# A change to a kernel

A Trainium2 kernel in raw Bass. Each change is traced through the code before it is run; then its result is given, and at the end why.

## The inputs

From the reference program:

~~~python
D_MODEL = 1024
BATCH = 1
SEQ = 256
DEPTH = 1
DEC_BATCH = 1
DEC_SEQ = 1024
PAST_LEN = 128
HEAD_DIM = 64
A_HEADS = 8
A_KV_HEADS = 2
A_GROUP = A_HEADS // A_KV_HEADS
B_HEADS = 8
B_KV_HEADS = 2
B_GROUP = B_HEADS // B_KV_HEADS
A_WIDTH = A_HEADS * HEAD_DIM
B_WIDTH = B_HEADS * HEAD_DIM
KV_A_WIDTH = A_KV_HEADS * HEAD_DIM
KV_B_WIDTH = B_KV_HEADS * HEAD_DIM
Q_BLOCK = 128
WINDOW = 128
GRID_W = 64
ROPE_THETA = 10000.0
AXIS_DIM = HEAD_DIM // 2
N_BUCKETS = 32
MAX_DISTANCE = 128
N_EXPERTS = 16
CAPACITY_FACTOR = 2
D_FF = 2048
N_MOD = 6
EPS = 1e-6
NEG_INF = -1e30
SPLIT_POINTS = (
    A_WIDTH,
    A_WIDTH + KV_A_WIDTH,
    A_WIDTH + 2 * KV_A_WIDTH,
    A_WIDTH + 2 * KV_A_WIDTH + B_WIDTH,
    A_WIDTH + 2 * KV_A_WIDTH + B_WIDTH + KV_B_WIDTH,
    A_WIDTH + 2 * KV_A_WIDTH + B_WIDTH + 2 * KV_B_WIDTH,
    A_WIDTH + 2 * KV_A_WIDTH + B_WIDTH + 2 * KV_B_WIDTH + D_MODEL,
)
IN_COLS = A_WIDTH + 2 * KV_A_WIDTH + B_WIDTH + 2 * KV_B_WIDTH + 2 * D_MODEL
def setup_inputs(seed: int = 0) -> dict:
    key = jax.random.key(seed)
    ks = jax.random.split(key, 24)
    def nrm(k, shape, scale):
        return jax.random.normal(k, shape, jnp.float32) * scale
    def gain(k, shape):
        return 1.0 + 0.02 * jax.random.normal(k, shape, jnp.float32)
    return {
        "x_prompt": nrm(ks[0], (BATCH, SEQ, D_MODEL), 1.0),
        "x_sample": nrm(ks[1], (DEC_BATCH, DEC_SEQ, D_MODEL), 1.0),
        "c_prompt": nrm(ks[2], (BATCH, D_MODEL), 1.0),
        "c_sample": nrm(ks[3], (DEC_BATCH, D_MODEL), 1.0),
        "w_ada": nrm(ks[4], (DEPTH, D_MODEL, N_MOD * D_MODEL), 0.5 * D_MODEL ** -0.5),
        "b_ada": nrm(ks[5], (DEPTH, N_MOD * D_MODEL), 0.01),
        "norm1_g": gain(ks[6], (DEPTH, D_MODEL)),
        "w_in": nrm(ks[7], (DEPTH, D_MODEL, IN_COLS), D_MODEL ** -0.5),
        "q_norm_g": gain(ks[8], (DEPTH, HEAD_DIM)),
        "k_norm_g": gain(ks[9], (DEPTH, HEAD_DIM)),
        "sink": nrm(ks[10], (DEPTH, B_HEADS), 0.5),
        "w_branch_a": nrm(ks[11], (DEPTH, A_WIDTH, D_MODEL), A_WIDTH ** -0.5),
        "w_branch_b": nrm(ks[12], (DEPTH, B_WIDTH, D_MODEL), B_WIDTH ** -0.5),
        "w_out": nrm(ks[13], (DEPTH, D_MODEL, D_MODEL), D_MODEL ** -0.5),
        "norm2_g": gain(ks[14], (DEPTH, D_MODEL)),
        "w_router": nrm(ks[15], (DEPTH, D_MODEL, N_EXPERTS), D_MODEL ** -0.5),
        "w_e_gate": nrm(ks[16], (DEPTH, N_EXPERTS, D_MODEL, D_FF), D_MODEL ** -0.5),
        "w_e_up": nrm(ks[17], (DEPTH, N_EXPERTS, D_MODEL, D_FF), D_MODEL ** -0.5),
        "w_e_down": nrm(ks[18], (DEPTH, N_EXPERTS, D_FF, D_MODEL), D_FF ** -0.5),
        "rel_bias": nrm(ks[19], (N_BUCKETS, B_HEADS), 0.5),
        "norm_f_g": gain(ks[20], (D_MODEL,)),
    }
def setup_inputs(seed=0):
    import zlib
    import numpy as np
    out = dict(_drawn_inputs(seed))
    spreads = {}
    factors = {'b_ada': 8.0,
     'norm1_g': 8.0,
     'q_norm_g': 8.0,
     'k_norm_g': 8.0,
     'sink': 8.0,
     'norm2_g': 8.0,
     'rel_bias': 5.213,
     'norm_f_g': 2.952}
    for name, (base, spread) in spreads.items():
        noise = np.random.default_rng([zlib.crc32(name.encode()), seed]).standard_normal(out[name].shape)
        drawn = base * np.exp(spread * noise) if base else spread * noise
        out[name] = jnp.asarray(drawn.astype(out[name].dtype))
    for name, factor in factors.items():
        out[name] = (out[name] * factor).astype(out[name].dtype)
    return out
~~~

## The kernel

This version passes the check below. Parts that the changes do not touch are left out, as marked.

~~~python
from contextlib import ExitStack
import numpy as np
import concourse.bass as bass
from concourse import mybir
F32 = mybir.dt.float32
BF16 = mybir.dt.bfloat16
U32 = mybir.dt.uint32
ALU = mybir.AluOpType
ACT = mybir.ActivationFunctionType
AX = mybir.AxisListType
P = 128
D = 1024
KD = D // P
SEQ, DEC = 256, 1024
TOK = SEQ + DEC
NT = TOK // P
PT_TILES = SEQ // P
HD = 64
NPAIR = 4
QKV = 1536
# ... lines 21 to 31 left out
CH = 4096
# ... lines 33 to 39 left out
    return tuple(np.ascontiguousarray(x.reshape(8, P, HD).transpose(1, 0, 2)) for x in (c, s))
# ... lines 41 to 55 left out
def attention_items():
    items = []
    for br in (0, 1):
        for lo, hi in ((0, PT_TILES), (PT_TILES, NT)):
            for qt in range(lo, hi):
                kts = list(range(lo, hi)) if br == 0 else list(range(max(lo, qt - 1), min(hi, qt + 2)))
# ... lines 62 to 65 left out
def plan_steps(items):
# ... lines 67 to 69 left out
    for t in range(NT):
        s.append(("G", t))
        if t + 2 < NT:
            s.append(("X", t + 2))
        if t >= 1:
            s.append(("Q", t - 1))
        s.append(("N", t))
# ... lines 77 to 137 stand in the diff
            s.append(("RT", t - 2))
        if 0 <= t - 3 < NT:
            s.append(("AT", t - 3))
        if t == 6:
            s.append(("K", 0))
        if t < NT:
# ... lines 144 to 158 left out
def encoder(nc, x_p, x_s, c_p, c_s, w_ada, b_ada, n1g, w_in, qg, kg, sink, w_ba, w_bb, w_out, n2g, w_router,
            w_gate, w_up, w_down, rel_bias, nfg, rope_c, rope_s, onehot, y_p, y_s):
    items = attention_items()
    NI = len(items)
    steps = plan_steps(items)
    jobs = [j for s in steps for j in t_jobs(s, items)]
    job_at = {j: n for n, j in enumerate(jobs)}
# ... lines 166 to 168 left out
    win_v = w_in[0].rearrange("(k p) n -> p k n", p=P)
    wout_v = w_out[0].rearrange("(k p) n -> p k n", p=P)
    wbr_v = [w[0].rearrange("(v j p) n -> v p j n", v=2, j=NPAIR) for w in (w_ba, w_bb)]
# ... lines 172 to 178 left out
    with ExitStack() as ctx:
        def sb(name, shape, dt=F32):
            return ctx.enter_context(nc.sbuf_tensor(name, shape, dt))
        def sem(name):
            return ctx.enter_context(nc.semaphore(name))
        arena = sb("arena", [P, 50816])
        def at(o, *dims):
            n = int(np.prod(dims))
            v = arena[:, o:o + n]
            if len(dims) == 2:
                v = v.rearrange("p (a b) -> p a b", a=dims[0])
            if len(dims) == 3:
                v = v.rearrange("p (a b c) -> p a b c", a=dims[0], b=dims[1])
            if len(dims) == 4:
                v = v.rearrange("p (a b c d) -> p a b c d", a=dims[0], b=dims[1], c=dims[2])
            return v
        def half_words(o, *dims):
            v = arena[:, o:o + int(np.prod(dims)) // 2].bitcast(BF16)
            if len(dims) == 2:
                return v.rearrange("p (a b) -> p a b", a=dims[0])
            return v.rearrange("p (a b c) -> p a b c", a=dims[0], b=dims[1])
# ... lines 200 to 209 stand in the diff
        oneh = at(24600, RELW)[0:33]
        xt = at(R4, 2, D)
        xn = at(R4 + 2048, 2, D)
        raw = at(R4 + 4096, QKV)
        rawB = raw[:, 768:1280].rearrange("p (j v d) -> p j v d", j=NPAIR, v=2)
        sq = at(R4 + 5632, 10, HD)
        t2 = at(R4 + 6272, 10, HD)
# ... lines 217 to 239 stand in the diff
        h2T = [at(18432, KD, P), at(46592, KD, P)]
        affS = at(47616, DEC)[0:NE]
        stage = [0, CH, 2 * CH]
        split = [(3 + n) * CH for n in range(6)]
        B = 9 * CH
        hidT = [half_words(B + 2560 * n, 2, KF, SLOTS) for n in range(2)]
# ... lines 246 to 256 left out
        ident = sb("ident", [P, P])
        ones = sb("ones", [P, P])
# ... lines 259 to 263 left out
        A2 = sb("A2", [P, KD, 2])
# ... lines 265 to 271 left out
        den = sb("den", [P, 3, 8])
        rinv = sb("rinv", [P, 2, 8])
# ... lines 274 to 290 left out
        ps = ctx.enter_context(nc.psum_tensor("ps", [P, 8, 512], F32))
# ... lines 292 to 299 left out
        t_done = sem("t_done")
# ... lines 301 to 305 left out
        ssq = sem("ssq")
        rms_in, rms_sqrt = sem("rms_in"), sem("rms_sqrt")
        xn_ready = sem("xn_ready")
        g_done, g_free = sem("g_done"), [sem(f"g_free{n}") for n in range(5)]
# ... lines 310 to 318 stand in the diff
        wos_hi, wos_ready = sem("wos_hi"), sem("wos_ready")
        out_done, out_free = sem("out_done"), sem("out_free")
        xo_in = [sem("xo_in0"), sem("xo_in1")]
# ... lines 322 to 345 left out
        def split_half(slot, a):
            parts = half_words(split[slot], 2, CH)
# ... lines 348 to 359 left out
        DOWN = (1, 0, 2, 3)
        xe_groups = [(0, 3), (3, 6), (6, 8)]
        n_exp = lambda i, hh: 2 * i + hh + 1
        first_b = next(i for i, x in enumerate(items) if x[0] == 1)
        def window(i):
            qt, kts = items[i][2:]
# ... lines 366 to 368 left out
        def probs(i, hh):
            if items[i][0] == 0:
                return Pb[:, i % 2, hh, 0:len(items[i][3]) * P]
            return PbB[:, i % 4, hh, slice(*window(i)[0])]
        def piece(i, n):
# ... lines 374 to 379 stand in the diff
        def _(sp):
            rows = [(0, 8, c_p[0].rearrange("(r p) -> r p", p=P)), (8, 8, c_s[0].rearrange("(r p) -> r p", p=P)),
                    (16, 48, b_ada[0].rearrange("(r p) -> r p", p=P)),
                    (64, 8, n1g[0].rearrange("(r p) -> r p", p=P)), (72, 8, n2g[0].rearrange("(r p) -> r p", p=P))]
            for r, n, src in rows:
                sp.dma_start(vec[r:r + n, :], src).then_inc(small_in, 16)
# ... lines 386 to 389 left out
            for c in range(4):
                sp.dma_start(at(ada_slot[c], KD, 512), ada_v[:, :, c * 512:(c + 1) * 512]).then_inc(ada_in[c], 16)
# ... lines 392 to 398 left out
            for k in range(3):
                a, b = [(0, 3), (3, 6), (6, 8)][k]
                sp.dma_start(wr[:, a:b, :], w_router[0].rearrange("(k p) e -> p k e", p=P)[:, a:b, :])\
# ... lines 402 to 407 stand in the diff
            for t in range(2, NT):
                sp.wait_ge(xn_ready, t - 1)
                sp.dma_start(xt[:, t % 2], token_rows(x_d, t)).then_inc(x_in[t % 2], 16)
            sp.wait_ge(g_done, 3 * NT)
            for c in range(4, 6):
                sp.dma_start(at(ada_slot[c], KD, 512), ada_v[:, :, c * 512:(c + 1) * 512]).then_inc(ada_in[4 + c % 2], 16)
            sp.wait_ge(bias_out, 16)
# ... lines 415 to 438 stand in the diff
                kind, q = c % 3, c // 3
                if kind < 2:
                    src = (w_gate, w_up)[kind][0, d + 1].rearrange("(k p) n -> p k n", p=P)[:, :, q * 512:(q + 1) * 512]
                    sp.dma_start(at(stage[kind], KD, 512), src).then_inc(w_ld[kind], 16)
                else:
                    load_down(d, q, 2)
            def load_down(e, q, kind):
                src = w_down[0, e].rearrange("(k p) n -> p k n", p=P)[:, 4 * DOWN[q]:4 * DOWN[q] + 4, :]
                sp.dma_start(at(stage[kind], 4, D), src).then_inc(w_ld[kind], 16)
# ... lines 448 to 487 left out
            sp.wait_ge(y_out, 16 * NT)
        @block.gpsimd
        def _(gp):
            gp.memset(ident[:], 0.0).then_inc(const, 1)
            gp.memset(sel[:], 0.0).then_inc(const, 1)
            gp.memset(ones[:], 1.0).then_inc(const, 1)
            gp.memset(cS[:], 0.0).then_inc(const, 1)
            gp.wait_ge(const, 4)
            gp.affine_select(out=ident[:], in_=ident[:], compare_op=ALU.not_equal, fill=1.0, base=0,
                             pattern=[[-1, P]], channel_multiplier=1).then_inc(const, 1)
            for q in range(4):
                gp.affine_select(out=sel[:], in_=sel[:], compare_op=ALU.not_equal, fill=1.0, base=-32 * q,
                                 pattern=[[-1, 2]], channel_multiplier=1).then_inc(const, 1)
# ... lines 501 to 506 stand in the diff
                    gp.wait_ge(mm_ready, n + 1)
                    tmp = sig[:, n % 2, 0, 0:w]
                    cols = slice(s[2] * 512, s[2] * 512 + w)
                    gp.tensor_tensor(tmp, tmp, sig[:, n % 2, 1, 0:w], ALU.add).then_inc(msum, 1)
                    gp.wait_ge(msum, n + 1)
                    gp.tensor_tensor(mergedS[:, s[1], cols], tmp, ones[:, 0:1].to_broadcast([P, w]), ALU.mult).then_inc(mhigh, 1)
                    gp.wait_ge(mhigh, n + 1)
                    gp.tensor_tensor(mergedS[:, KD + s[1], cols], tmp, mergedS[:, s[1], cols], ALU.subtract)\
                        .then_inc(merged_ready, 1)
# ... lines 516 to 527 left out
            def split_rows(mods, highs, n, par):
                d0, d1 = xe_groups[n]
                src = xe32[:, (3 * par + n) % 2, 0:d1 - d0]
# ... lines 531 to 536 left out
            def split_hidden(e, p, highs, par):
                f = 2 * p
                src = hid32[:, f % 4:f % 4 + 2]
# ... lines 540 to 597 left out
        def _(ac):
            def job(s, n=0):
                j = job_at[(s, n)]
                ac.wait_ge(t_done, j + 1)
                return ps[:, bank_of(j)], t_free[j % 3]
# ... lines 603 to 614 left out
            for s in steps:
                k = s[0]
                if k == "vec":
                    b, free = job(s)
# ... lines 619 to 622 left out
                if k == "br":
                    b, free = job(s)
                    ac.activation(brow[:, s[1], :], b[:, 0:RELW], ACT.Copy).then_inc(brow_ready, 1)
                if k == "AR":
                    c = s[1]
                    b, free = job(s)
# ... lines 629 to 667 left out
                if k == "Q":
                    t = s[1]
                    for br in range(2):
# ... lines 671 to 676 stand in the diff
                    w = len(kts) * P
                    for hh in range(2):
                        ac.wait_ge(nm_ready, 2 * i + hh + 1)
                        if br == 0:
                            p_ = probs(i, hh)
                            src = ps[:, 2 * hh:2 * hh + 2].rearrange("p a b -> p (a b)")[:, 0:w]
                        else:
                            p_ = src = PbB[:, i % 4, hh, slice(*window(i)[1])]
                        ac.activation(p_, src, ACT.Exp, bias=nm[:, i % 4, hh:hh + 1],
                                      accum_out=den[:, i // NPAIR % 3, 2 * j + hh:2 * j + hh + 1]).then_inc(e_done, 1)
                if k == "TE" and not piece_vec(*s[1:]):
                    i, n = s[1:]
                    hh, a = piece(i, n)
# ... lines 690 to 714 stand in the diff
                if k == "GT":
                    n = s[1]
                    b, free = job(s)
                    if n < 4:
                        ins = ac.activation(gt1b[:, n // 2, (n % 2) * 512:(n % 2) * 512 + 512], b, ACT.Copy)
                    elif n < 6:
# ... lines 721 to 725 left out
                    ins.then_inc(gt_ready, 1)
                if k == "K" and s[1] == 1:
                    for b in range(2):
                        ac.wait_ge(x1_out[b], 16 * (NT // 2))
# ... lines 730 to 794 left out
        def _(ve):
            count = [0]
            def link(ins):
                count[0] += 1
                ins.then_inc(chain, 1)
                ve.wait_ge(chain, count[0])
            def job(s, n=0):
                j = job_at[(s, n)]
                ve.wait_ge(t_done, j + 1)
                return ps[:, bank_of(j)], t_free[j % 3]
# ... lines 805 to 843 left out
            for s in steps:
# ... lines 845 to 913 left out
                if k == "Q":
# ... lines 915 to 917 left out
                    b, free = job(s, 2)
# ... lines 919 to 926 left out
                if k == "MX":
                    i = s[1]
                    br, j, qt, kts = items[i]
                    w = len(kts) * P
                    if br == 0:
                        for hh in range(2):
                            ve.wait_ge(s_done, 2 * i + hh + 1)
                            src = ps[:, 2 * hh:2 * hh + 2].rearrange("p a b -> p (a b)")[:, 0:w]
                            ve.tensor_reduce(nm[:, i % 4, hh:hh + 1], src, AX.X, ALU.max, negate=True).then_inc(nm_ready, 1)
                    else:
# ... lines 937 to 939 left out
                        ve.wait_ge(t_done, job_at[(("T", old, n_parts(items[old]) - 1), 0)] + 1)
                        ve.wait_ge(s_done, 2 * i + 2)
# ... lines 942 to 944 left out
                        ve.tensor_tensor(p_, ps[:, 2 * (i % 2):2 * (i % 2) + 2, cols], both, ALU.add).then_inc(b_done, 1)
                        ve.wait_ge(b_done, n_add(i))
                        ve.tensor_reduce(nm[:, i % 4], p_, AX.X, ALU.max, negate=True).then_inc(nm_ready, 2)
                if k == "TE" and piece_vec(*s[1:]):
                    i, n = s[1:]
                    hh, a = piece(i, n)
                    b, free = job(("T", i, n))
# ... lines 952 to 982 stand in the diff
                    w = half_words(mws[m % 2], 2, MW)
                    ve.tensor_tensor(w[:, 1], at(mw, MW), w[:, 0], ALU.subtract).then_inc(ws_done, 1)
                if k == "WO":
                    h = s[1]
                    for q in range(2):
                        a = slice(2048 * q, 2048 * q + 2048)
                        ve.wait_ge(wos_hi, 2 * h + q + 1)
                        ve.tensor_tensor(wos[h][:, 1, a], wo[h].rearrange("p k n -> p (k n)")[:, a], wos[h][:, 0, a],
                                         ALU.subtract).then_inc(wos_ready, 1)
                if k == "GT":
                    n = s[1]
                    if n % 4 >= 2:
                        ve.wait_ge(t_done, job_at[(("GT", n - 2), 0)] + 1)
# ... lines 996 to 1000 left out
                if k == "M":
                    n = s[1] * 3 + s[2]
                    w = 256 if s[2] == 2 else 512
                    for b in range(2):
                        ve.wait_ge(sig_ready, 2 * n + 2)
                        x = sig[:, n % 2, b, 0:w]
                        ins = ve.tensor_tensor(x, x, ps[:, 4 * (n % 2) + 2 + b, 0:w], ALU.mult)
                    ins.then_inc(mm_ready, 1)
# ... lines 1009 to 1014 stand in the diff
                        ve.wait_ge(x1_out[t % 2], 16 * (t // 2))
                    o = ps[:, 2 * (t % 2):2 * (t % 2) + 2].rearrange("p a b -> p (a b)")
                    ve.tensor_tensor(x1[:, t % 2], o, gt1b[:, g], ALU.mult).then_inc(out_free, 1)
                    ve.wait_ge(out_free, t + 1)
                    ve.tensor_tensor(x1[:, t % 2], x1[:, t % 2], xo[:, t % 2], ALU.add).then_inc(x1_ready, 1)
                    norm_in(NT + t)
                    ve.tensor_scalar(xn2[:, t % 2], x1[:, t % 2], rs[:, t % 2, 3:4], None, ALU.mult).then_inc(xn2_ready, 1)
# ... lines 1022 to 1024 left out
                if k == "RT":
                    t = s[1]
                    ve.wait_ge(r_done, t + 1)
                    ve.tensor_reduce(rst[:, t % 2, 0:1], ps[:, 4, 0:NE], AX.X, ALU.max, negate=True).then_inc(rmax, 1)
# ... lines 1029 to 1031 left out
                if k == "AT":
                    t = s[1]
                    b, free = job(s)
# ... lines 1035 to 1042 left out
                if k == "I":
                    for n, (dst, c) in enumerate(((idx[0], CAP_P), (idx4, P), (gv[0], P), (idx[1], CAP_S), (gv[1], CAP_S))):
                        b, free = job(s, n)
# ... lines 1046 to 1108 left out
            for t in range(NT):
                ve.wait_ge(f_ss, t + 1)
                ve.tensor_scalar(rs[:, t % 2, 5:6], rs[:, t % 2, 4:5], 1.0 / D, EPS, ALU.mult, ALU.add).then_inc(f_v, 1)
                ve.wait_ge(f_sq, t + 1)
                link(ve.reciprocal(rs[:, t % 2, 7:8], rs[:, t % 2, 6:7]))
                ve.scalar_tensor_tensor(out=finy[:, t], in0=fin[:, t], scalar=rs[:, t % 2, 7:8], in1=nfb,
                                        op0=ALU.mult, op1=ALU.mult).then_inc(y_ready, 1)
        @block.tensor
        def _(pe):
            freed = {}
            uses = [0, 0, 0]
            for n, (s, _) in enumerate(jobs):
                if s[0] == "br":
                    freed[n] = (brow_ready, s[1] + 1)
                elif s[0] == "AR":
                    freed[n] = (modrow_ready, s[1] + 1)
                elif s[0] == "AC":
# ... lines 1126 to 1131 stand in the diff
                    uses[n % 3] += 1
                    freed[n] = (t_free[n % 3], uses[n % 3])
            def bank(s, n=0):
                j = job_at[(s, n)]
                if j >= 3:
                    pe.wait_ge(*freed[j - 3])
                return ps[:, bank_of(j)]
            def split_product(out, w, x, start, stop):
                w_hi, w_lo = w
                x_hi, x_lo = x
                pe.matmul(out, w_hi, x_hi, start=start, stop=False)
                pe.matmul(out, w_hi, x_lo, start=False, stop=False)
                return pe.matmul(out, w_lo, x_hi, start=False, stop=stop)
# ... lines 1145 to 1148 left out
            for s in steps:
# ... lines 1150 to 1163 left out
                if k == "AR":
# ... lines 1165 to 1170 left out
                    for kk in range(KD):
                        q = kk % 4
                        ins = pe.matmul(b[32 * q:32 * q + 32, :], cS[:, kk, :], wv[:, kk, :], start=(kk < 4), stop=(kk >= 4),
                                        tile_position=(0, 32 * q))
                    ins.then_inc(t_done, 1)
                if k == "AC":
# ... lines 1177 to 1181 left out
                    for q in range(4):
                        ins = pe.matmul(b[:, 2 * q:2 * q + 2], mr[:, q * P:(q + 1) * P], sel[:], start=(q == 0), stop=True,
                                        skip_group_check=True)
                    ins.then_inc(t_done, 1)
                if k in ("X", "X2"):
                    t = s[1]
                    pe.wait_ge(xn_ready if k == "X" else xn2_ready, t + 1)
                    src = (xn if k == "X" else xn2)[:, t % 2]
                    for half in range(2):
                        b = bank(s, half)
                        for q in range(4):
                            kk = half * 4 + q
# ... lines 1194 to 1225 left out
                if k == "S":
                    i = s[1]
                    br, j, qt, kts = items[i]
# ... lines 1229 to 1244 left out
                    else:
# ... lines 1246 to 1248 left out
                        for hh in range(2):
                            r = slice(64 * hh, 64 * hh + 64)
                            pe.matmul(ps[:, 2 * (i % 2) + hh, slice(*window(i)[0])], qT[r, br, j, qt * P:(qt + 1) * P],
                                      kT[r, br, k0:k0 + w], start=True, stop=True, tile_position=(64 * hh, 0))\
                                .then_inc(s_done, 1)
                if k == "T":
                    i, n = s[1:]
                    hh, a = piece(i, n)
                    pe.wait_ge(e_done, 2 * i + hh + 1)
# ... lines 1258 to 1260 left out
                    ins.then_inc(t_done, 1)
                if k == "PV":
                    i = s[1]
                    br, j, qt, kts = items[i]
                    for n in range(n_parts(items[i])):
# ... lines 1266 to 1285 stand in the diff
                        ins = pe.matmul(b[:, q * P:(q + 1) * P], ones[:], dg[:, s[1] % 2, q, :], start=(q == 0), stop=True,
                                        skip_group_check=True)
                    ins.then_inc(t_done, 1)
                if k == "M":
                    m, c = s[1], s[2]
# ... lines 1291 to 1303 stand in the diff
                    for b in range(2):
                        wg = [half_words(o + KD * P // 2 * b, KD, P) for o in part]
                        for kk in range(KD):
# ... lines 1307 to 1312 stand in the diff
                        for kk in range(NPAIR):
                            ins = split_product(out, [x[:, kk, :] for x in wb],
                                                [oT[:, NPAIR * b + kk, 4 * c:4 * c + w // P, q * P:(q + 1) * P]
                                                 for q in range(2)], kk == 0, kk == NPAIR - 1)
                    ins.then_inc(m_done, 1)
# ... lines 1318 to 1332 stand in the diff
                if k == "RT":
                    t = s[1]
                    jx = job_at[(("X2", t), 1)]
                    pe.wait_ge(*freed[jx])
                    pe.wait_ge(*freed[jx - 1])
# ... lines 1338 to 1385 left out
            def down(q, slot, par):
# ... lines 1387 to 1393 left out
                for kf in range(4):
                    x_hi, x_lo = [hidT[par][:, n, 4 * DOWN[q] + kf, CAP_S:SLOTS] for n in range(2)]
                    for n, x in ((0, x_hi), (0, x_lo), (1, x_hi)):
                        for g in range(4):
                            ins = pe.matmul(ps[32 * g:32 * g + 32, 5, 0:256], x, wv[n][:, kf, 256 * g:256 * g + 256],
                                            start=q + kf == 0 and x is x_hi and n == 0, stop=q == 3 and kf == 3 and n == 1,
                                            tile_position=(0, 32 * g))
# ... lines 1401 to 1432 left out
            expert_tensor(NE - 1, 1, "last")
# ... lines 1434 to 1441 left out
def kernel(**inputs):
# ... lines 1443 to 1447 left out
    for name, a in [(n, inputs[n]) for n in _INS] + [("rope_c", cos), ("rope_s", sin), ("onehot", bucket_onehot())]:
        a = np.ascontiguousarray(a)
        arrays[name] = a
        args.append(nc.dram_tensor(name, a.shape, mybir.dt.from_np(a.dtype), kind="ExternalInput").ap())
    for name, shape in (("y_prompt", (1, SEQ, D)), ("y_sample", (1, DEC, D))):
        args.append(nc.dram_tensor(name, shape, F32, kind="ExternalOutput").ap())
# ... lines 1454 to 1456 left out
~~~

## The check

Each version is built for the chip and then run in the instruction-level simulator with its race detector on. The run must end, and the outputs must be finite and agree with the reference within bounds. A version can fail by a data race, a semaphore race, a deadlock, NaN or inf, wrong values, a read of memory that it has not written, or a refusal by the build. The simulator fills memory that was never written with NaN and refuses most reads of bytes that still belong to an earlier tile.

## Change 1, to the kernel above

~~~diff
--- before.py
+++ after.py
@@ -77,61 +77,64 @@
         if t + 3 < NT:
             s.append(("XP", t + 3))
     s.append(("Q", NT - 1))
-    c, s_ac, t, pv = 4, 4, 0, 0
+    c, s_ac, t, pv, normed = 4, 4, 0, 0, set()
     first_b = next(i for i, x in enumerate(items) if x[0] == 1)
-    normed = []
-    for i in range(len(items) + 5):
+    hs = 0
+    for i in range(len(items) + 4):
         if i == first_b:
             s.append(("Z",))
         parts = []
         if t < len(items) and t <= i - (1 if i <= first_b else 2):
             parts = [("T", t, n) for n in range(n_parts(items[t]))]
             t += 1
+        copies = [("TE",) + x[1:] for x in parts]
+        done = i - (4 if i <= first_b + 4 else 5)
+        if done >= 0 and done % NPAIR == 0 and done < len(items) and (done < first_b) == (i <= first_b + 4):
+            s.append(("RB", done // NPAIR))
         early = 2 if len(parts) == 4 else 0
-        s += parts[:early] + [("TE",) + x[1:] for x in parts[:early]]
+        s += parts[:early] + copies[:early]
         if i < len(items):
             s += [("S", i), ("MX", i)]
+        if s_ac < c:
+            s.append(("AC", s_ac))
+            s_ac += 1
         s += parts[early:3]
         if early:
-            s.append(("TE",) + parts[2][1:])
+            s += copies[early:3]
         if i < len(items):
             s.append(("EX", i))
-        last = parts[3:]
-        ready = pv < len(items) and pv <= (t - 2 if parts else t - 1)
-        if ready:
+        if pv < len(items) and pv <= (t - 2 if parts else t - 1):
+            if pv % NPAIR == NPAIR - 1:
+                s.append(("OT", pv // NPAIR))
             s.append(("PV", pv))
             pv += 1
-        s += last
-        s += [("TE",) + x[1:] for x in (last or parts)]
-        if normed:
-            s += [("OT", normed[0]), ("OL", normed[0])]
-            normed = []
-        if ready and pv % NPAIR == 0:
+        s += parts[3:] + copies[3 if early else 0:]
+        if pv and pv % NPAIR == 0 and (pv // NPAIR - 1,) not in normed:
             s.append(("NM", pv // NPAIR - 1))
-            normed = [pv // NPAIR - 1]
-        if c > 4 and s_ac < c:
-            s.append(("AC", s_ac))
-            s_ac += 1
-        if i >= first_b + 2 and i % 4 == 2 and c < 12:
+            normed.add((pv // NPAIR - 1,))
+        if i >= first_b - 6 and i % 2 == 0 and c < 12:
             s.append(("AR", c))
             c += 1
-    s.append(("A2",))
-    assert t == len(items) and pv == len(items) and not normed and s_ac == 12
-    s.append(("HS", 0))
-    s += [("GT", n) for n in range(4)]
-    s += [("WS", 0), ("HS", 1), ("HS", 2)]
+        if i >= first_b + 11 and i % 2 and hs < NT:
+            s.append(("HS", hs))
+            hs += 1
+        if i == len(items):
+            s += [("A2",), ("WS", 0)]
+    assert hs == NT
+    assert t == len(items) and pv == len(items) and len(normed) == len(items) // NPAIR and s_ac == 12
     for m in range(KD):
         s.append(("M", m, 0))
         if m + 1 < KD:
             s.append(("WS", m + 1))
         s.append(("M", m, 1))
         if m == KD - 1:
-            s.append(("WO", 0))
+            s += [("WO", 0), ("WO", 1)]
         s.append(("M", m, 2))
-    s.append(("WO", 1))
     for t in range(NT + 3):
         if t < NT:
             s.append(("O", t))
+        if t == 0:
+            s += [("GT", n) for n in range(4)]
         if 0 <= t - 1 < NT:
             s.append(("X2", t - 1))
         if 0 <= t - 2 < NT:
@@ -200,10 +203,11 @@
         hT = at(0, KD, TOK)
         qT = at(10240, 2, NPAIR, TOK)
         kT = at(20480, 2, TOK)
-        V = at(25600, 2, NT, P)
+        V = at(23552, 2, NT, P)
         R3, R4 = 28160, 40448
+        RH = 29184
         ada_slot = {c: o for c, o in enumerate([0, 4096, 10240, 14336])}
-        ada_slot.update({c: R3 + CH * (c % 2) for c in range(4, 12)})
+        ada_slot.update({c: RH + CH * (c % 2) for c in range(4, 12)})
         wqkv = [at(R3 + CH * c, KD, 512) for c in range(3)]
         brow = at(20480, 8, RELW)
         relb = at(26700, 8, P)[0:33]
@@ -217,23 +221,24 @@
         qf = at(R4 + 6912, 2, 10, HD)
         tabs = at(R4 + 8192, 4, 8, HD)
         modrow0 = at(R4 + 6912, 2, 512)
-        Pb = at(R4, 2, 2, 1024)
-        PbB = at(R4, 8, 386).rearrange("p (i h) w -> p i h w", h=2)
-        oh = at(R4 + 4096, 2, 512)
-        PT = at(R3 + 2 * CH, 2, 2, 8, P)
-        biasm = at(R4 + 6128, 8, 386)
-        modrow1 = at(R4 + 9216, 2, 512)
-        dg = at(R4, 2, 4, P)
+        Pb = at(41472, 2, 2, 1024)
+        PbB = at(41472, 8, 386).rearrange("p (i h) w -> p i h w", h=2)
+        PTs = [at(37376, 2, 2, 8, P), at(44560, 2, 2, 3, P)]
+        on = [at(45568, 2, 512), at(39424, 2, 512)]
+        rb = [at(23040, 512), at(40448, 512)]
+        biasm = at(46592, 8, 386)
+        modrow1 = at(49728, 2, 512)
+        dg = at(46592, 2, 4, P)
         oT = half_words(10240, 2 * NPAIR, NT, 2 * P)
-        hTs = half_words(R3, 2 * KD, TOK)
+        hTs = half_words(RH, 2 * KD, TOK)
         mergedS = half_words(0, 2 * KD, TOK)
         MW = 3 * KD * P
-        mw = 20480
-        mws = [mw + MW, 42496]
-        wo = [at(38400, KD, 512), at(38400 + CH, KD, 512)]
-        sig = at(46592, 2, 2, 512)
-        gt1b = at(48640, 2, D)
-        wos = [half_words(23552, 2, CH), half_words(28160, 2, CH)]
+        mw = 26112
+        mws = [20480, 43520]
+        wo = [at(39424, KD, 512), at(24576, KD, 512)]
+        sig = at(47616, 2, 2, 512)
+        gt1b = at(33280, 2, D)
+        wos = [half_words(20480, 2, CH), half_words(39424, 2, CH)]
         xo = at(12288, 2, D)
         x1 = at(14336, 2, D)
         xn2 = at(16384, 2, D)
@@ -310,9 +315,10 @@
         q_in, q_sqrt, qf_ready = sem("q_in"), sem("q_sqrt"), sem("qf_ready")
         s_done, nm_ready, e_done = sem("s_done"), sem("nm_ready"), sem("e_done")
         b_done = sem("b_done")
-        pv_done, o_norm = sem("pv_done"), sem("o_norm")
+        pv_done, o_norm, o_split = sem("pv_done"), sem("o_norm"), sem("o_split")
+        rinv_ready, rb_ready, rb_copied = sem("rinv_ready"), sem("rb_ready"), sem("rb_copied")
         dg_ready, gt_ready = sem("dg_ready"), sem("gt_ready")
-        o_hi, hs_hi, hs_done, ws_hi, ws_done = sem("o_hi"), sem("hs_hi"), sem("hs_done"), sem("ws_hi"), sem("ws_done")
+        o_high, hs_hi, hs_done, ws_hi, ws_done = sem("o_hi"), sem("hs_hi"), sem("hs_done"), sem("ws_hi"), sem("ws_done")
         mw_in, wo_in = [sem("mw_in0"), sem("mw_in1")], [sem("wo_in0"), sem("wo_in1")]
         m_done, sig_ready, mm_ready, merged_ready = sem("m_done"), sem("sig_ready"), sem("mm_ready"), sem("merged_ready")
         msum, mhigh = sem("msum"), sem("mhigh")
@@ -374,6 +380,10 @@
             return (n // 2, 4 * (n % 2)) if n_parts(items[i]) == 4 else (n, 0)
         def piece_vec(i, n):
             return items[i][0] == 0 and piece(i, n)[0] == 0
+        def on_of(g):
+            return on[NPAIR * g >= first_b][:, g % 2]
+        def rb_of(g):
+            return rb[NPAIR * g >= first_b]
         n_add = lambda i: i - first_b + 1
         block = ctx.enter_context(nc.Block())
         @block.sync
@@ -402,6 +412,13 @@
                     .then_inc(table_in, 16)
             for c in range(3):
                 sp.dma_start(wqkv[c], win_v[:, :, c * 512:(c + 1) * 512]).then_inc(win_in, 16)
+            def mw_load(m):
+                for b in range(2):
+                    c0 = QKV + b * D + m * P
+                    sp.dma_start(at(mw + 1024 * b, KD, P), win_v[:, :, c0:c0 + P]).then_inc(mw_in[m % 2], 16)
+                    for v in range(2):
+                        sp.dma_start(at(mw + 2048 + 512 * b, NPAIR, P)[v * 64:v * 64 + 64],
+                                     wbr_v[b][v][:, :, m * P:(m + 1) * P]).then_inc(mw_in[m % 2], 16)
             sp.wait_ge(brow_ready, 8)
             sp.dma_start(brow_d.ap()[0:P * 8 * RELW].rearrange("(p n) -> p n", p=P),
                          brow.rearrange("p h r -> p (h r)")).then_inc(bias_out, 16)
@@ -415,24 +432,17 @@
             sp.wait_ge(t_done, job_at[(("Q", NT - 1), 2)] + 1)
             skew = bass.AP(tensor=brow_d, offset=127, ap=[[8 * RELW - 1, P], [RELW, 8], [1, 384]])
             sp.dma_start(biasm[:, :, 1:385], skew).then_inc(bias_in, 16)
+            mw_load(0)
             for c in range(6, 12):
                 sp.wait_ge(t_done, job_at[(("AR", c - 2), 0)] + 1)
                 sp.dma_start(at(ada_slot[c], KD, 512), ada_v[:, :, c * 512:(c + 1) * 512]).then_inc(ada_in[4 + c % 2], 16)
-            sp.wait_ge(pv_done, NI)
-            for m in range(KD):
-                if m >= 1:
-                    sp.wait_ge(ws_done, m)
-                w = mw
-                for b in range(2):
-                    c0 = QKV + b * D + m * P
-                    sp.dma_start(at(w + 1024 * b, KD, P), win_v[:, :, c0:c0 + P]).then_inc(mw_in[m % 2], 16)
-                    for v in range(2):
-                        sp.dma_start(at(w + 2048 + 512 * b, NPAIR, P)[v * 64:v * 64 + 64],
-                                     wbr_v[b][v][:, :, m * P:(m + 1) * P]).then_inc(mw_in[m % 2], 16)
+            for m in range(1, KD):
+                sp.wait_ge(ws_done, m)
+                mw_load(m)
                 if m == 1:
-                    sp.wait_ge(gt_ready, 4)
+                    sp.wait_ge(o_split, NI // NPAIR)
                     sp.dma_start(wo[0], wout_v[:, :, 0:512]).then_inc(wo_in[0], 16)
-            sp.wait_ge(m_done, 3 * KD)
+            sp.wait_ge(ws_done, KD)
             sp.dma_start(wo[1], wout_v[:, :, 512:1024]).then_inc(wo_in[1], 16)
             sp.wait_ge(mm_ready, 3 * KD)
             def load_chunk(d, c):
@@ -501,6 +511,36 @@
                 gp.wait_ge(const, 6 + q)
             for s in steps:
                 k = s[0]
+                if k == "RB":
+                    g = s[1]
+                    if g:
+                        gp.wait_ge(t_done, job_at[(("OT", g - 1), 0)] + 1)
+                    if NPAIR * g == first_b:
+                        gp.wait_ge(pv_done, first_b)
+                    gp.wait_ge(rinv_ready, g + 1)
+                    gp.tensor_tensor(rb_of(g).rearrange("p (h d) -> p h d", d=HD),
+                                     ones[:, 0:HD].unsqueeze(1).to_broadcast([P, 8, HD]),
+                                     rinv[:, g % 2].unsqueeze(2).to_broadcast([P, 8, HD]), ALU.mult).then_inc(rb_ready, 1)
+                if k == "NM":
+                    g = s[1]
+                    br, _, qt, _ = items[NPAIR * g]
+                    o = oT[:, NPAIR * br:NPAIR * br + NPAIR, qt]
+                    src = on_of(g).rearrange("p (j q) -> p j q", j=NPAIR)
+                    gp.wait_ge(o_norm, g + 1)
+                    gp.tensor_tensor(o[:, :, 0:P], src, ones[:, 0:NPAIR].unsqueeze(2).to_broadcast([P, NPAIR, P]), ALU.mult)\
+                        .then_inc(o_high, 1)
+                    gp.wait_ge(o_high, g + 1)
+                    gp.tensor_tensor(o[:, :, P:2 * P], src, o[:, :, 0:P], ALU.subtract).then_inc(o_split, 1)
+                if k == "HS":
+                    t = s[1]
+                    if t == 0:
+                        gp.wait_ge(t_done, job_at[(("AR", 11), 0)] + 1)
+                        gp.wait_ge(pv_done, first_b)
+                    a, z = t * P, t * P + P
+                    gp.tensor_tensor(hTs[:, 0:KD, a:z], hT[:, :, a:z], ones[:, 0:KD].unsqueeze(2).to_broadcast([P, KD, P]),
+                                     ALU.mult).then_inc(hs_hi, 1)
+                    gp.wait_ge(hs_hi, t + 1)
+                    gp.tensor_tensor(hTs[:, KD:2 * KD, a:z], hT[:, :, a:z], hTs[:, 0:KD, a:z], ALU.subtract).then_inc(hs_done, 1)
                 if k == "M":
                     n = (s[1] * 3 + s[2])
                     w = 256 if s[2] == 2 else 512
@@ -671,6 +711,12 @@
                         b, free = job(s, br)
                         ac.activation(qT[:, br, :, t * P:(t + 1) * P], b.rearrange("p (j q) -> p j q", j=NPAIR),
                                       ACT.Copy, scale=1.0 if br == 0 else HD ** -0.5).then_inc(free, 1)
+                if k == "OT":
+                    g = s[1]
+                    b, free = job(s)
+                    if g >= 2:
+                        ac.wait_ge(o_split, g - 1)
+                    ac.activation(on_of(g), b, ACT.Copy).then_inc(rb_copied, 1)
                 if k == "EX":
                     i = s[1]
                     br, j, qt, kts = items[i]
@@ -690,25 +736,25 @@
                     b, free = job(("T", i, n))
                     if i >= 2:
                         ac.wait_ge(pv_done, i - 1)
+                    if i == first_b:
+                        ac.wait_ge(o_split, first_b // NPAIR)
                     z = min(4, len(items[i][3]) - a)
-                    ac.activation(PT[:, i % 2, hh, a:a + z, :], b[:, 0:z * P].rearrange("p (n q) -> p n q", n=z),
+                    ac.activation(PTs[items[i][0]][:, i % 2, hh, a:a + z, :], b[:, 0:z * P].rearrange("p (n q) -> p n q", n=z),
                                   ACT.Copy).then_inc(free, 1)
-                if k == "OT":
-                    br, _, qt, _ = items[NPAIR * s[1]]
-                    b, _ = job(s)
-                    ac.activation(oT[:, NPAIR * br:NPAIR * br + NPAIR, qt, 0:P], b.rearrange("p (j q) -> p j q", j=NPAIR),
-                                  ACT.Copy).then_inc(o_hi, 1)
-                if k == "HS":
-                    a, z = 512 * s[1], min(512 * s[1] + 512, TOK)
-                    ac.activation(hTs[:, 0:KD, a:z], hT[:, :, a:z], ACT.Copy).then_inc(hs_hi, 1)
                 if k == "WS":
                     m = s[1]
+                    if m == 0:
+                        ac.wait_ge(s_done, 2 * NI)
+                        ac.wait_ge(t_done, job_at[(("OT", first_b // NPAIR - 1), 0)] + 1)
                     ac.wait_ge(mw_in[m % 2], 96 * (m // 2 + 1))
                     ac.activation(half_words(mws[m % 2], 2, MW)[:, 0], at(mw, MW), ACT.Copy).then_inc(ws_hi, 1)
                 if k == "WO":
                     h = s[1]
                     ac.wait_ge(wo_in[h], 16)
-                    ac.wait_ge(m_done, 3 * KD - 3 if h == 0 else 3 * KD)
+                    if h == 0:
+                        ac.wait_ge(m_done, 3 * KD - 3)
+                    else:
+                        ac.wait_ge(wos_ready, 2)
                     for q in range(2):
                         a = slice(2048 * q, 2048 * q + 2048)
                         ac.activation(wos[h][:, 0, a], wo[h].rearrange("p k n -> p (k n)")[:, a], ACT.Copy).then_inc(wos_hi, 1)
@@ -952,31 +998,19 @@
                     if i >= 2:
                         ve.wait_ge(pv_done, i - 1)
                     z = min(4, len(items[i][3]) - a)
-                    ve.tensor_copy(PT[:, i % 2, hh, a:a + z, :], b[:, 0:z * P].rearrange("p (n q) -> p n q", n=z))\
+                    ve.tensor_copy(PTs[0][:, i % 2, hh, a:a + z, :], b[:, 0:z * P].rearrange("p (n q) -> p n q", n=z))\
                         .then_inc(free, 1)
+                if k == "RB":
+                    g = s[1]
+                    ve.wait_ge(e_done, 2 * NPAIR * (g + 1))
+                    if g >= 2:
+                        ve.wait_ge(rb_ready, g - 1)
+                    ve.reciprocal(rinv[:, g % 2], den[:, g % 3]).then_inc(rinv_ready, 1)
                 if k == "NM":
                     g = s[1]
-                    ve.wait_ge(e_done, 2 * NPAIR * (g + 1))
-                    link(ve.reciprocal(rinv[:, g % 2], den[:, g % 3]))
+                    ve.wait_ge(rb_copied, g + 1)
                     ve.wait_ge(pv_done, NPAIR * (g + 1))
-                    if g >= 2:
-                        ve.wait_ge(t_done, job_at[(("OT", g - 2), 0)] + 1)
-                    ve.tensor_tensor(oh[:, g % 2].rearrange("p (h d) -> p h d", d=HD),
-                                     ps[:, 4].rearrange("p (h d) -> p h d", d=HD),
-                                     rinv[:, g % 2].unsqueeze(2).to_broadcast([P, 8, HD]), ALU.mult).then_inc(o_norm, 1)
-                if k == "OL":
-                    g = s[1]
-                    br, _, qt, _ = items[NPAIR * g]
-                    b, free = job(("OT", g))
-                    ve.wait_ge(o_hi, g + 1)
-                    o = oT[:, NPAIR * br:NPAIR * br + NPAIR, qt]
-                    ve.tensor_tensor(o[:, :, P:2 * P], b.rearrange("p (j q) -> p j q", j=NPAIR), o[:, :, 0:P],
-                                     ALU.subtract).then_inc(free, 1)
-                if k == "HS":
-                    a, z = 512 * s[1], min(512 * s[1] + 512, TOK)
-                    ve.wait_ge(hs_hi, s[1] + 1)
-                    ve.tensor_tensor(hTs[:, KD:2 * KD, a:z], hT[:, :, a:z], hTs[:, 0:KD, a:z], ALU.subtract)\
-                        .then_inc(hs_done, 1)
+                    ve.tensor_tensor(on_of(g), ps[:, 4], on_of(g), ALU.mult).then_inc(o_norm, 1)
                 if k == "WS":
                     m = s[1]
                     ve.wait_ge(ws_hi, m + 1)
@@ -1009,6 +1043,8 @@
                 if k == "XO":
                     t = s[1]
                     g = group_of(t)
+                    if t == 0:
+                        ve.wait_ge(gt_ready, 4)
                     ve.wait_ge(out_done, t + 1)
                     ve.wait_ge(xo_in[t % 2], 16 * (t // 2 + 1))
                     if t >= 2:
@@ -1126,6 +1162,8 @@
                     freed[n] = (mod_ready, s[1] + 1)
                 elif s[0] == "GT":
                     freed[n] = (gt_ready, s[1] + 1)
+                elif s[0] == "OT":
+                    freed[n] = (rb_copied, s[1] + 1)
                 elif s[0] == "I":
                     freed[n] = (idx_ready, jobs[n][1] + 1)
                 else:
@@ -1266,20 +1304,23 @@
                         pe.wait_ge(*freed[job_at[(("T", i, n), 0)]])
                     if i % NPAIR == 0 and i:
                         pe.wait_ge(o_norm, i // NPAIR)
-                    for hh in range(2):
-                        o = j * P + hh * HD
-                        for n, kt in enumerate(kts):
-                            ins = pe.matmul(ps[:, 4, o:o + HD], PT[:, i % 2, hh, n, :], V[:, br, kt, hh * HD:hh * HD + HD],
-                                            start=(n == 0), stop=(n == len(kts) - 1))
+                    for n, kt in enumerate(kts):
+                        for hh in range(2):
+                            ins = pe.matmul(ps[hh * 64:hh * 64 + 64, 4, j * P:(j + 1) * P],
+                                            V[:, br, kt, hh * 64:hh * 64 + 64], PTs[br][:, i % 2, hh, n, :],
+                                            start=(n == 0), stop=(n == len(kts) - 1), tile_position=(0, 64 * hh))
                     ins.then_inc(pv_done, 1)
                 if k == "OT":
                     g = s[1]
-                    pe.wait_ge(o_norm, g + 1)
+                    pe.wait_ge(rb_ready, g + 1)
                     b = bank(s)
                     for j in range(NPAIR):
-                        ins = pe.transpose(b[:, j * P:(j + 1) * P], oh[:, g % 2, j * P:(j + 1) * P], ident[:])
+                        ins = pe.matmul(b[:, j * P:(j + 1) * P], rb_of(g)[:, j * P:(j + 1) * P], ident[:],
+                                        start=(j == 0), stop=True, skip_group_check=True)
                     ins.then_inc(t_done, 1)
                 if k == "GT":
+                    if s[1] == 0:
+                        pe.wait_ge(mm_ready, 3 * KD)
                     b = bank(s)
                     pe.wait_ge(dg_ready, s[1] + 1)
                     for q in range(4):
@@ -1291,13 +1332,14 @@
                     n = m * 3 + c
                     w = 256 if c == 2 else 512
                     if n == 0:
+                        pe.wait_ge(b_done, n_add(NI - 1))
+                    if n == 1:
                         drained()
-                        pe.wait_ge(*freed[job_at[(("OT", NI // NPAIR - 1), 0)]])
-                        pe.wait_ge(e_done, 2 * NI)
+                        pe.wait_ge(o_norm, NI // NPAIR)
                     if c == 0:
                         pe.wait_ge(ws_done, m + 1)
                     if m == 0:
-                        pe.wait_ge(hs_done, c + 1)
+                        pe.wait_ge(hs_done, min(4 * c + 4, NT))
                     if n >= 2:
                         pe.wait_ge(mm_ready, n - 1)
                     part = [mws[m % 2] + MW // 2 * q for q in range(2)]
@@ -1307,6 +1349,8 @@
                             split_product(ps[:, 4 * (n % 2) + b, 0:w], [x[:, kk, :] for x in wg],
                                           [hTs[:, q * KD + kk, c * 512:c * 512 + w] for q in range(2)],
                                           kk == 0, kk == KD - 1)
+                    if n == 0:
+                        pe.wait_ge(o_split, NI // NPAIR)
                     for b in range(2):
                         wb = [half_words(o + KD * P + NPAIR * P // 2 * b, NPAIR, P) for o in part]
                         out = ps[:, 4 * (n % 2) + 2 + b, 0:w].rearrange("p (t q) -> p t q", q=P)
@@ -1318,15 +1362,16 @@
                 if k == "O":
                     t = s[1]
                     if t == 0:
-                        pe.wait_ge(mm_ready, 3 * KD)
-                        pe.wait_ge(merged_ready, 3 * KD)
+                        pe.wait_ge(mm_ready, 3 * KD - 1)
+                    if t % 4 == 0:
+                        pe.wait_ge(merged_ready, 3 * (KD - 1) + t // 4 + 1)
                     if t >= 2:
                         pe.wait_ge(out_free, t - 1)
-                    for u, h in {0: ((0, 0), (1, 0), (0, 1)), 1: ((1, 1),)}.get(t, ((t, 0), (t, 1))):
+                    for h in range(2):
                         pe.wait_ge(wos_ready, 2 * h + 2)
                         for kk in range(KD):
-                            ins = split_product(ps[:, 2 * (u % 2) + h],
-                                                [mergedS[:, n * KD + kk, u * P:(u + 1) * P] for n in range(2)],
+                            ins = split_product(ps[:, 2 * (t % 2) + h],
+                                                [mergedS[:, n * KD + kk, t * P:(t + 1) * P] for n in range(2)],
                                                 [wos[h][:, n, kk * 512:(kk + 1) * 512] for n in range(2)],
                                                 kk == 0, kk == KD - 1)
                     ins.then_inc(out_done, 1)
~~~

### Trace

1. The diff in order.
   - `plan_steps`: adds `RB`; moves `OT` ahead of the last `PV` of a group; puts `AC`/`AR`/`HS` inside the attention loop; puts `A2`, `WS 0` at i=80; puts `GT` after `O 0`.
   - Layout: V, ada slots, Pb/PbB, PTs, biasm, modrow1, dg, hTs, mw, mws, wo, sig, gt1b, wos move; `on` and `rb` are new.
   - Semaphores: `o_split`, `rinv_ready`, `rb_ready`, `rb_copied` are new, and `o_high` replaces `o_hi`.
   - SP: `mw_load(0)` is early, and the wo loads take new waits.
   - GpSimd: new `RB`, `NM`, `HS`.
   - ScalarE: `OT` copies to `on`; WS/WO waits change.
   - VectorE: `RB` reciprocal, `NM` multiply, and `gt_ready` at `XO 0`.
   - PE: OT freed by `rb_copied`; PV transposed; OT by matmul; M, GT and O waits change.

2. Schedule by hand, with NI=80 and first_b=40.
   - At i=1 T0 is emitted, and at i=2 T1 and PV0. At i=5 the order is OT0, PV3, NM0; RB0 came at i=4, after EX3 at i=3.
   - At i=40: RB9, T39, PV38. At i=41 there are no parts, so pv<=39 gives OT9, PV39, NM9. At i=42: T40, no PV. At i=43: PV40.
   - RB10 is refused at i=44 and taken at i=45 (done=40); OT10 is at i=46. Last: RB19 at i=81, OT19/PV79/NM19 at i=82, inside range 84.
   - AR4..11 fall at i=34..48, with the last AC at 49. HS0..9 fall at i=51..69. The asserts hold.

3. Can the new chain hang? VectorE `RB` waits `e_done` 8(g+1), met by an earlier EX. GpSimd waits `rinv_ready`, plus `t_done` of OT g-1, which is three steps back. PE OT waits `rb_ready` g+1; ScalarE OT waits `t_done`; VectorE NM waits `rb_copied` and `pv_done` 4(g+1); GpSimd NM waits `o_norm`. The riskiest is ScalarE's `if i == first_b: ac.wait_ge(o_split, first_b // NPAIR)` at i=42. It needs NM9, whose parts are all at i=41 or earlier on every queue. It closes.

4. Bank accounting. `freed` for OT becomes `(rb_copied, s[1] + 1)`, so OT no longer counts in `uses`; ScalarE increments `rb_copied` and not `free`. The counts agree.

5. PV numerics. `out` is partitions 64hh..64hh+63, columns j*128..; the stationary is V (128 keys by 64) and the moving operand is PT (keys by queries), so the result is (head dim, query). The two hh groups interleave in bank 4. The Trainium skill (PSUM page) says `first_mm` clears per bank and written quadrant, so hh=0 and hh=1 are independent. A start at j=1 clears only bits of the finished j=0 columns. OT multiplies rb transposed by ident: row hh*64+d, column j*128+q holds 1/`den` of index 2j+hh. VectorE multiplies the two. Values agree.

6. Attention memory, in words.
   - PTs[0] 37376..41472, Pb 41472..45568, PbB to 44560, PTs[1] 44560..46096, on[0] 45568..46592, on[1] 39424..40448, rb[0] 23040..23552, rb[1] 40448..40960.
   - rb[1] and on[1] lie in PTs[0] slot 1. GpSimd waits `pv_done` 40 at g=10; ScalarE's copy follows through OT. Closed.
   - PTs[1] lies over Pb slot 1 and on[0]. TE40 follows T39 on PE and waits `o_split` 10. Closed.
   - `on` reuse is guarded by `o_split` g-1, rinv by `rb_ready` g-1, rb by OT g-1, and bank 4 by `o_norm`.
   - The oT tile of (jj, qt) occupies exactly the words of qT tile (br, j, qt), whose S reads precede that group's PV.

7. hTs 29184..39424 covers the ada slots (to 37376) and PTs[0] slot 0. HS0 waits AR11's `t_done` and `pv_done` 40. `mw_load(0)` at 26112..29184 follows the last Q transpose, so wqkv reads are over. M asks `hs_done` 4, 8, 10 for c=0, 1, 2, which is right for 512, 512, 256 tokens.

8. Merge memory.
   - mws[0] 20480..23552 covers kT and rb[0]: WS0 waits `s_done` 160 and OT9.
   - mws[1] 43520..46592 is written after ScalarE has met `m_done` 1, and PE passed `o_split` 20 before that increment.
   - wo[0] 39424..43520 waits `o_split` 20. wo[1] 24576..28672 waits `ws_done` 8.
   - wos[0] over mws[0] waits `m_done` 21. wos[1] over wo[0] waits `wos_ready` 2.
   - sig and dg sit on biasm: M0 waits `b_done` for item 79, and dg is written by VectorE after it has waited `b_done` for its own bias adds.
   - gt1b 33280..35328 lies in hTs; GT0 follows all M on PE. All close. How later GT uses of dg at 46592 sit against buffers after the routing phase is left out.

9. PSUM handover. M0 uses banks 0..3, last read in attention by the bias add. M1 uses 4..7 after `drained()` and `o_norm` 20; the body of `drained` is left out. O0 uses banks 0, 1 after `mm_ready` 23, which covers n=22; n=23 sits in 4..7, and GT waits `mm_ready` 24 before banks 5..7. `merged_ready` 22, 23, 24 for t=0, 4, 8 matches n=21, 22, 23 done.

10. V at 23552..26112 now meets brow. RELW must be at least 511 for the skewed read, so brow reaches about 24568; the old V at 25600 did not meet it. Does a V write follow brow's DMA out? kT already lies wholly in brow, so some wait on `bias_out` must stand ahead of its writer, yet V of tile 0 may be written before Q 0. The lines that write V are left out; this stays open and cannot be decided from the print.

11. The new GpSimd operands are all SBUF: `rb`, `rinv`, `on`, `hT`, `ones`, and bf16 outputs as in its merged split. No GpSimd operand is in PSUM, and the arena ends at 50816 with modrow1 at 50752.

12. Forecast: every printed overlap meets a wait and no queue cycle appears. The riskiest printed access is PTs[1] over on[0], closed by `o_split` at first_b; the residual risk is a race of V against brow's store in unseen lines. A pass is the likelier outcome.

Verdict before the run: it passes the check (chance of passing: 67 in 100).

### Result

The version passed the check. It also gave the right result on a Trainium2 chip.

## Why change 1 passed

A near version failed with a data race:

~~~text
RaceCondition: Single-core race (core 0)
READ(arena) without proper synchronization with prior op WRITE(arena) which is Activation instruction #535, but this READ is only synchronized with Activation instructions through #534.
Prior Instruction I-3133 : ACT Activation wait:S[t_done]>=328 out=[dt.float32@arena_set+33280:[[50816, 128], [1, 512]]] in=[dt.float32@ps_set+2560:[[4096, 128], [1, 512]], 0, 1, 0] func=ActivationFunctionType.Copy  update:S[gt_ready]++1
[cut]
~~~

From that version to this one:

~~~diff
--- before.py
+++ after.py
@@ -1044,4 +1044,6 @@
                     t = s[1]
                     g = group_of(t)
+                    if t == 0:
+                        ve.wait_ge(gt_ready, 4)
                     ve.wait_ge(out_done, t + 1)
                     ve.wait_ge(xo_in[t % 2], 16 * (t // 2 + 1))
~~~

`GT` moved from before the merge to just behind `O 0`. ScalarE's `GT` copies fill `gt1b`, and VectorE reads it at `XO 0` in `ve.tensor_tensor(x1[:, t % 2], o, gt1b[:, g], ALU.mult)`.

Before the change, SP's `sp.wait_ge(gt_ready, 4)` stood ahead of the `wo[0]` load. ScalarE's `WO` waited for that load, and VectorE waited on `wos_hi`, so the copies were ordered before the read. Now SP waits `o_split` there, and the copies come after `O 0`.

`XO 0` waits `out_done` 1, which PE raises at the end of `O 0`, ahead of the `GT` matmuls in its stream. So it does not cover the copies. VectorE's `GT` wait is on `t_done` of `GT n-2`: a PE result, not the ScalarE copy.

The line that closes this is `ve.wait_ge(gt_ready, 4)` under `if t == 0:`, which covers both halves of both groups. The near version lacks only that. Its message names the unordered write: ScalarE's Copy from `ps_set+2560` (bank 5) to `arena_set+33280`, 512 wide, which is `gt1b` group 0, first half, with `gt_ready`++1. The reader is cut off; it is likely the `XO 0` multiply. The rule, that a read needs proper synchronization with an earlier write of another engine, comes from the message.

The trace in hindsight. No step decided it fully. Step 1 lists `gt_ready` at `XO 0`, but no step follows the `gt1b` read; step 8 treats only the write over hTs ("GT0 follows all M on PE"). The schedule, layout and bank sums recount correctly.

Step 1 is false in "puts `AC`/`AR`/`HS` inside the attention loop": `AC` and `AR` already stood in that loop and only take new places there; `HS` alone moves in. Step 3 is false in "three steps back": for g=10, RB10 is at i=45 and OT9 at i=41, four back. Step 5 is false in "clears only bits of the finished j=0 columns": by the PSUM page the start clears all of bank 4 in the written quadrants, other columns included; the values still hold. Step 12 is false in "every printed overlap meets a wait": step 10 left V over brow open, and V at 23552..26112 also meets `oneh` at 24600, which no step names.

Step 10's doubt rested on left-out lines; the pass settles it for the simulator, and the chip run gave right values. Steps 8 and 9 also rest on left-out lines: ScalarE's `m_done` wait and `drained`.

To carry over. When a producer step is moved later and a wait on its semaphore is removed elsewhere, follow each reader of its buffer and check that a wait it still meets covers the producer's write, not only an earlier step of another engine.
